# A change to a kernel

A Trainium2 kernel in Tile for eight cores. Each change is traced through the code before it is run; then its result is given, and at the end why.

## The inputs

From the reference program:

~~~python
D_MODEL = 1024
BATCH = 1
SEQ = 512
DEPTH = 1
HEAD_DIM = 64
N_HEADS_FOX = 8
N_HEADS_DSA = 8
N_IDX_HEADS = 8
IDX_DIM = 64
TOPK_MAX = 256
Q_BLOCK = 128
N_BUCKETS = 32
MAX_DISTANCE = 128
D_FF = 2816
EPS = 1e-6
NEG_INF = -1e30
FOX_W = N_HEADS_FOX * HEAD_DIM
DSA_W = N_HEADS_DSA * HEAD_DIM
IDX_Q_W = N_IDX_HEADS * IDX_DIM
IN_SPLITS = (FOX_W, FOX_W, FOX_W, N_HEADS_FOX,
             DSA_W, HEAD_DIM, HEAD_DIM,
             IDX_Q_W, IDX_DIM, N_IDX_HEADS,
             D_MODEL, D_MODEL)
IN_WIDTH = 3 * FOX_W + N_HEADS_FOX + DSA_W + 2 * HEAD_DIM + IDX_Q_W + IDX_DIM + N_IDX_HEADS + 2 * D_MODEL
kernel_name = "hybrid_fox_dsa_macaron_gated"
_drawn_inputs = setup_float32
def setup_float32(seed: int = 0) -> dict:
    key = jax.random.key(0)
    ks = jax.random.split(key, 24)
    f32 = jnp.float32
    def dense(k, fan_in, fan_out):
        return jax.random.normal(k, (fan_in, fan_out), f32) * fan_in ** -0.5
    def gain(k, n):
        return 1.0 + 0.02 * jax.random.normal(k, (n,), f32)
    return {
        "x": jax.random.normal(ks[0], (BATCH, SEQ, D_MODEL), f32),
        "ffn1_norm": gain(ks[1], D_MODEL),
        "ffn1_w_gate": dense(ks[2], D_MODEL, D_FF),
        "ffn1_w_up": dense(ks[3], D_MODEL, D_FF),
        "ffn1_w_down": dense(ks[4], D_FF, D_MODEL),
        "mix_norm": gain(ks[5], D_MODEL),
        "w_in": dense(ks[6], D_MODEL, IN_WIDTH),
        "b_forget": 1.0 + 0.1 * jax.random.normal(ks[7], (N_HEADS_FOX,), f32),
        "fox_q_norm": gain(ks[8], HEAD_DIM),
        "fox_k_norm": gain(ks[9], HEAD_DIM),
        "dsa_q_norm": gain(ks[10], HEAD_DIM),
        "dsa_k_norm": gain(ks[11], HEAD_DIM),
        "rel_bias": 0.5 * jax.random.normal(ks[12], (N_BUCKETS, N_HEADS_DSA), f32),
        "w_branch_a": dense(ks[13], FOX_W, D_MODEL),
        "w_branch_b": dense(ks[14], DSA_W, D_MODEL),
        "w_out": dense(ks[15], D_MODEL, D_MODEL),
        "ffn2_norm": gain(ks[16], D_MODEL),
        "ffn2_w_gate": dense(ks[17], D_MODEL, D_FF),
        "ffn2_w_up": dense(ks[18], D_MODEL, D_FF),
        "ffn2_w_down": dense(ks[19], D_FF, D_MODEL),
    }
def setup_float32(seed=0):
    import zlib
    import numpy as np
    out = dict(_drawn_inputs(seed))
    spreads = {}
    factors = {'ffn1_norm': 4.753,
     'mix_norm': 4.041,
     'b_forget': 4.808,
     'fox_q_norm': 8.0,
     'fox_k_norm': 8.0,
     'dsa_q_norm': 8.0,
     'dsa_k_norm': 8.0,
     'ffn2_norm': 7.522,
     'rel_bias': 3.072}
    for name, (base, spread) in spreads.items():
        noise = np.random.default_rng([zlib.crc32(name.encode()), seed]).standard_normal(out[name].shape)
        drawn = base * np.exp(spread * noise) if base else spread * noise
        out[name] = __import__('jax').numpy.asarray(drawn.astype(out[name].dtype))
    for name, factor in factors.items():
        out[name] = (out[name] * factor).astype(out[name].dtype)
    return out
def setup_inputs():
    return {k: jnp.asarray(v).astype(jnp.bfloat16) for k, v in setup_float32(0).items()}
~~~

## The kernel

This version passes the check below. Parts that the changes do not touch are left out, as marked.

~~~python
import math
from contextlib import ExitStack
import numpy as np
import ml_dtypes
from concourse import mybir
import concourse.bass as bass
dt = mybir.dt
A = mybir.AluOpType
AF = mybir.ActivationFunctionType
X = mybir.AxisListType.X
F32, F16, BF = dt.float32, dt.float16, dt.bfloat16
GROUPS = [list(range(8))]
AX = ("core_a", "core_b", "hbm")
EPS = 1e-6
WARM = 6
ET = mybir.EngineType
KO = (0, 2, 4, 6, 1, 3, 5, 7)
MT = [(0, 128), (128, 128), (256, 96)]
NEG = -1e30
def input_shard_spec():
    s = {}
    for n in ("ffn1", "ffn2"):
        s[n + "_w_gate"] = (None, AX)
        s[n + "_w_up"] = (None, AX)
        s[n + "_w_down"] = (AX, None)
    return s
def _bucket(rel):
    relf = np.maximum(rel, 1).astype(np.float32)
    large = 16 + (np.log(relf / np.float32(16)) / np.float32(math.log(8.0)) * np.float32(16)).astype(np.int32)
    large = np.minimum(large, 31)
    return np.where(rel < 16, rel, large)
def _consts(nc):
# ... lines 33 to 56 left out
    one = np.full((128, 128), 1 / 1024, np.float32)
    cb = np.concatenate([blk, dup[0], dup[1], one, sel.reshape(128, 512), flip], 1).astype(bf)
    swap = np.roll(eye, 64, axis=1)
    cf = np.concatenate([eye, np.ones((128, 128), np.float32), swap, one, 2 * eye], 1).astype(np.float32)
    q = np.arange(512).reshape(8, 64)
    k = np.arange(512)
    fm = np.where(k[None, None, :] <= q[:, :, None], 0.0, NEG)
    fm = np.concatenate([fm, fm], 1).astype(bf)
    im = np.zeros((8, 128, 256), np.float32)
    for s in range(2):
        key = ((2 * np.arange(4)[:, None] + s) * 64 + np.arange(64)[None, :]).reshape(-1)
        im[:, s * 64:s * 64 + 64, :] = np.where(key[None, None, :] <= q[:, :, None],
                                                -key[None, None, :] * 1e-36, NEG)
    return (nc.inline_tensor(eye.astype(bf), name="c_id"), nc.inline_tensor(oh[:33].astype(bf), name="c_oh"),
            nc.inline_tensor(cb, name="c_bf"), nc.inline_tensor(cf, name="c_f32"),
            nc.inline_tensor(fm, name="c_fm"), nc.inline_tensor(im, name="c_im"))
class Arena:
    def __init__(self, pool, limit):
        self.pool, self.limit, self.placed = pool, limit, []
    def __call__(self, name, shape, dtype, s, e):
        n = int(np.prod(shape[1:])) * {F32: 4, F16: 2, BF: 2}[dtype]
        n = (n + 31) // 32 * 32
        busy = sorted((o, o + m) for o, m, a, b in self.placed if not (b < s or e < a))
        off = 0
        for lo, hi in busy:
            if off + n <= lo:
                break
            off = max(off, hi)
        assert off + n <= self.limit, (name, off, n)
        self.placed.append((off, n, s, e))
        return self.pool.tile(list(shape), dtype, name=name, offset=off)
def kernel(tc, ins, outs):
    nc = tc.nc
    with tc.sbuf_pool(name="sb", bufs=1) as sb, tc.psum_pool(name="ps", bufs=1) as pp:
        _body(tc, nc, ins, outs, sb, pp)
def _body(tc, nc, ins, outs, sb, pp):
    V, S, G, T = nc.vector, nc.scalar, nc.gpsimd, nc.tensor
    al = Arena(sb, 206 * 1024)
    seq = [0]
    def bank(i):
        seq[0] += 1
        return pp.tile([128, 512], F32, name=f"bk{seq[0]}", tag=f"b{i}")
    def mm(o, l, r, start, stop):
        T.matmul(o, l, r, start=start, stop=stop, skip_group_check=True)
    d = {k: v[tuple([slice(None)] * len(v.shape))] for k, v in ins.items()}
    c_id, c_oh, c_bf, c_f32, c_fm, c_im = _consts(nc)
    xr = d["x"][0]
    w_idx = al("w_idx", [128, 8, 712], BF, 0, 4)
    w_mid = al("w_mid", [128, 8, 2056], BF, 0, 4)
    w_gat = [al(f"w_gat{i}", [128, 8, 1024], BF, 0, 4) for i in range(2)]
    idt = al("idt", [128, 128], BF, 0, 9)
    oht = al("oht", [33, 576], BF, 0, 0)
    cb = al("cb", [128, 1152], BF, 0, 9)
    cf = al("cf", [128, 640], F32, 0, 9)
    gcol = al("gcol", [128, 28], F32, 0, 9)
    qkg = al("qkg", [128, 2], F32, 0, 9)
    fmask = al("fmask", [128, 512], BF, 0, 5)
    imask = al("imask", [128, 256], F32, 0, 5)
    xoT = al("xoT", [128, 8, 64], F32, 0, 2)
    small = al("small", [128, 64], F32, 0, 9)
    x_sb = [al(f"x_sb{t}", [128, 1024], BF, 0, 0) for t in range(4)]
    wg = al("wg", [128, 8, 352], BF, 0, 0)
    wu = al("wu", [128, 8, 352], BF, 0, 0)
    wd = al("wd", [128, 3, 1024], BF, 0, 1)
    ident = idt[:]
    blk, dup0, dup1, ones_b = (cb[:, i * 128:(i + 1) * 128] for i in range(4))
    sel = cb[:, 512:1024]
    flip = cb[:, 1024:1152]
    identf, onesf, swapf, meanf, two_i = (cf[:, i * 128:(i + 1) * 128] for i in range(5))
    S.preload_act_table_set("exp_and_others")
    nc.scalar.dma_start(out=idt[:], in_=c_id[:, :])
# ... lines 128 to 131 left out
    for t in range(4):
        nc.sync.dma_start(out=x_sb[t][:], in_=xv[:, t, :])
    nc.sync.dma_start(out=wg[:], in_=d["ffn1_w_gate"].rearrange("(k p) f -> p k f", p=128))
    nc.sync.dma_start(out=wu[:], in_=d["ffn1_w_up"].rearrange("(k p) f -> p k f", p=128))
    nc.sync.dma_start(out=cf[:], in_=c_f32[:, :])
    bfb = al("bfb", [8, 1], BF, 0, 9)
    rb = al("rb", [64, 8], BF, 0, 0)
    G.memset(rb[:], 1.0)
    for i, n in enumerate(("mix_norm", "ffn2_norm")):
        G.dma_start(out=ng2[i * 8:(i + 1) * 8, :], in_=d[n].rearrange("(k p) -> k p", p=128))
    for i, n in enumerate(("fox_q_norm", "fox_k_norm", "dsa_q_norm", "dsa_k_norm")):
        G.dma_start(out=ng2[16 + i:17 + i, :].rearrange("o (a b) -> o a b", a=2),
                    in_=d[n].unsqueeze(0).unsqueeze(0).to_broadcast([1, 2, 64]))
    G.dma_start(out=bfb[:], in_=d["b_forget"].unsqueeze(1))
    G.dma_start(out=rb[0:32, :], in_=d["rel_bias"])
    pid = nc.sync.partition_id()
    xo = al("xo", [64, 1024], BF, 0, 1)
    nc.sync.dma_start(out=oht[:], in_=c_oh[:, bass.ds(448 - pid * 64, 576)])
    nc.sync.dma_start(out=xo[:], in_=xr[bass.ds(pid * 64, 64), :])
    for mt, (o, m) in enumerate(MT):
        nc.sync.dma_start(out=wd[0:m, mt, :], in_=d["ffn1_w_down"][o:o + m, :])
    wv = d["w_in"].rearrange("(k p) f -> p k f", p=128)
    nc.sync.dma_start(out=cb[:], in_=c_bf[:, :])
    nc.sync.dma_start(out=w_idx[:], in_=wv[:, :, 2056:2768])
    nc.sync.dma_start(out=imask[:], in_=c_im[bass.ds(pid, 1), :, :].rearrange("o p k -> (o p) k"))
    nc.sync.dma_start(out=fmask[:], in_=c_fm[bass.ds(pid, 1), :, :].rearrange("o p k -> (o p) k"))
    nc.sync.dma_start(out=w_mid[:], in_=wv[:, :, 0:2056])
    wa = al("wa", [128, 4, 1024], BF, 0, 6)
    wb = al("wb", [128, 4, 1024], BF, 2, 6)
    nc.sync.dma_start(out=wa[:], in_=d["w_branch_a"].rearrange("(k p) f -> p k f", p=128))
    bt0 = al("bt0", [128, 4, 512], BF, 0, 5)
    cl = al("cl", [40, 64], BF, 0, 4)
    offb = al("offb", [104, 8], BF, 0, 5)
# ... lines 165 to 168 left out
    with tc.manual_schedule(engines={ET.PE}):
# ... lines 170 to 173 left out
        for i in range(9):
            mm(b[:], zw[:, 0:128], zw, True, True)
        wikd = al("wikd", [128, 8, 128], BF, 0, 2)
        wdkd = al("wdkd", [128, 8, 128], BF, 0, 3)
        wiwd = al("wiwd", [128, 8, 128], BF, 0, 2)
        G.memset(wiwd[:], 0.0)
        G.tensor_copy(wiwd[:, :, 0:8], w_idx[:, :, 704:712])
        for hf in range(2):
            G.tensor_copy(wikd[:, :, hf * 64:hf * 64 + 64], w_idx[:, :, 640:704])
            G.tensor_copy(wdkd[:, :, hf * 64:hf * 64 + 64], w_idx[:, :, 0:64])
        qbdF = al("qbdF", [128, 4, 128], F16, 1, 5)
        qbdD = al("qbdD", [128, 4, 128], F16, 1, 5)
        G.memset(qbdF[:], 0.0)
        G.memset(qbdD[:], 0.0)
        b = bank(7)
        mm(b[:, 0:8], ng1[:], ident[0:8, 0:8], True, True)
        V.tensor_copy(gcol[:, 0:8], b[:, 0:8])
        hi = [al(f"hi{k}", [128, 512], F16, 0, 0) for k in range(8)]
        lo = [al(f"lo{k}", [128, 512], F16, 0, 0) for k in range(8)]
        sq_j = al("sq_j", [128, 1024], BF, 0, 0)
        ss = small[:, 0:4]
        rs4 = small[:, 4:8]
        mhalf = small[:, 8:12]
        epsc = small[:, 12:13]
        G.memset(mhalf, -0.5)
        G.memset(epsc, EPS)
        for t in range(4):
            if t % 2 == 0:
                S.activation(out=sq_j[:], in_=x_sb[t][:], func=AF.Square, accum_out=ss[:, t:t + 1])
            else:
                V.tensor_tensor_reduce(out=sq_j2[:], in0=x_sb[t][:], in1=x_sb[t][:], scale=1.0, scalar=0.0, op0=A.mult, op1=A.add,
                                       accum_out=ss[:, t:t + 1])
        pts = []
        for i in range(4):
            seq[0] += 1
            pts.append(pp.tile([128, 1024], BF, name=f"pt{i}", tag=f"b{3 + i}"))
# ... lines 210 to 213 left out
        for k in KO:
            src = pts[k // 2][:, (k % 2) * 512:(k % 2) * 512 + 512]
            S.activation(out=hi[k][:], in_=src, func=AF.Copy, scale=gcol[:, k:k + 1])
            V.scalar_tensor_tensor(out=lo[k][:], in0=src, scalar=gcol[:, k:k + 1], in1=hi[k][:], op0=A.mult, op1=A.subtract)
        ms4 = small[:, 16:20]
        V.tensor_scalar(out=ms4, in0=ss, scalar1=1.0 / 1024, scalar2=EPS, op0=A.mult, op1=A.add)
        G.tensor_tensor(out=rs4, in0=ms4, in1=mhalf, op=A.pow)
        R1f = al("R1f", [128, 512], F32, 0, 0)
        tsb = al("tsb", [8, 576], BF, 0, 0)
        def between1(mt):
            if mt == 0:
                rb_ = bank(5)
                for t in range(4):
                    dg = al(f"dg{t}", [128, 128], F32, 0, 0)
                    V.tensor_scalar(out=dg[:], in0=identf, scalar1=rs4[:, t:t + 1], scalar2=None, op0=A.mult)
                    mm(rb_[:, t * 128:(t + 1) * 128], onesf, dg[:], True, True)
                S.copy(R1f[:], rb_[:])
                b = bank(6)
                mm(b[0:8, :], rb[0:33, :], oht[:, 0:512], True, True)
                V.tensor_copy(tsb[:, 0:512], b[0:8, :])
                b = bank(6)
                mm(b[0:8, 0:64], rb[0:33, :], oht[:, 512:576], True, True)
                V.tensor_copy(tsb[:, 512:576], b[0:8, 0:64])
            if mt == 1:
                b = bank(5)
                mm(b[:, 0:20], ng2[:], ident[0:20, 0:20], True, True)
                V.tensor_copy(gcol[:, 8:28], b[:, 0:20])
                V.scalar_tensor_tensor(out=qkg[:, 0:1], in0=gcol[:, 24:25], scalar=0.125, in1=gcol[:, 25:26], op0=A.mult, op1=A.mult)
                V.scalar_tensor_tensor(out=qkg[:, 1:2], in0=gcol[:, 26:27], scalar=0.125, in1=gcol[:, 27:28], op0=A.mult, op1=A.mult)
                b = bank(6)
                for k in range(8):
                    mm(b[:, k * 64:(k + 1) * 64], xo[:, k * 128:(k + 1) * 128], ident[0:64, 0:64], True, True)
                V.tensor_copy(xoT[:].rearrange("p k t -> p (k t)"), b[:])
        ah = [al(f"ah{i}", [128, 512], F16, 0, 1) for i in range(3)]
        aL = [al(f"aL{i}", [128, 512], F16, 0, 1) for i in range(3)]
        tg = [al(f"tg{i}", [128, 512], F32, 0, 1) for i in range(2)]
        tt = [al(f"tt{i}", [128, 512], F32, 0, 1) for i in range(2)]
        tcn = [al(f"tc{i}", [128, 512], F32, 0, 1) for i in range(2)]
        tanhs = []
        def ep1(mt, m, pg, pu):
            i = mt % 2
            g, t_, c = tg[i][0:m, :], tt[i][0:m, :], tcn[i][0:m, :]
            a = t_
            V.tensor_tensor(out=g, in0=pg[0:m, :], in1=R1f[0:m, :], op=A.mult)
            tanhs.append(S.activation(out=t_, in_=g, func=AF.Tanh, scale=0.5))
            V.tensor_tensor(out=c, in0=pu[0:m, :], in1=R1f[0:m, :], op=A.mult)
            V.tensor_tensor(out=c, in0=c, in1=g, op=A.mult)
            V.scalar_tensor_tensor(out=a, in0=t_, scalar=1.0, in1=c, op0=A.add, op1=A.mult)
            S.copy(ah[mt][0:m, :], a)
            V.tensor_tensor(out=aL[mt][0:m, :], in0=a, in1=ah[mt][0:m, :], op=A.subtract)
        gb = [[bank(i) for i in ((0, 1), (2, 7))[mt]] for mt in range(2)]
        def half(mt, w, src, first):
            o, m = MT[mt]
            for k in KO:
                mm(gb[mt][w][0:m, :], (wg, wu)[w][:, k, o:o + m], src[k][:], first and k == KO[0], not first and k == KO[7])
        for w in range(2):
            for k in KO:
                for mt in range(2):
                    mm(gb[mt][w][:], (wg, wu)[w][:, k, mt * 128:mt * 128 + 128], hi[k][:], k == 0, False)
        between1(0)
        for mt in range(2):
            for w in range(2):
                half(mt, w, lo, False)
            if mt:
                between1(1)
            ep1(mt, 128, *gb[mt])
        gb.append([bank(3), bank(4)])
        for w in range(2):
            half(2, w, hi, True)
            half(2, w, lo, False)
        ep1(2, MT[2][1], *gb[2])
    tscr = nc.dram_tensor("tscr", [8, 576], BF)
    with tc.manual_schedule(engines={ET.SP}):
        nc.sync.dma_start(out=tscr[:, :], in_=tsb[:])
        nc.sync.dma_start(out=wa[:], in_=d["w_branch_a"].rearrange("(k p) f -> p k f", p=128))
        for h in range(8):
            src = tscr[h:h + 1, 0:512]
            src = bass.AP(src.tensor, src.offset, [[1, 64], [1, 512]])
            nc.sync.dma_start(out=bt0[(h % 2) * 64:(h % 2) * 64 + 64, h // 2, :], in_=src)
        nc.sync.dma_start(out=w_gat[0][:], in_=wv[:, :, 2768:3792])
    Q = [al(f"Q{i}", [128, 8, 128 if i < 3 else 64], F32, 0, 1) for i in range(5)]
    IKA = al("IKA", [128, 8, 128], F16, 0, 4)
    KA = al("KA", [128, 8, 320], F16, 0, 5)
    VA = al("VA", [128, 4, 576], F16, 0, 5)
    CUM = al("CUM", [40, 8, 64], BF, 0, 5)
    P = [al(f"P{i}", [128, 8, 128 if i < 3 else 64], F32, 1, 1) for i in range(5)]
    x1T = al("x1T", [128, 8, 64], F32, 1, 6)
    xg = al("xg", [128, 8, 64], F32, 1, 2)
    xh = al("xh", [128, 8, 64], F16, 1, 4)
    xl = al("xl", [128, 8, 64], F16, 1, 2)
    sq = al("sq", [128, 8, 64], F32, 1, 2)
    with tc.collective(replica_groups=GROUPS, shared_outs=[t[:] for t in Q] + [IKA[:], KA[:], VA[:], CUM[:]], sems=9) as cc:
        def xch(i, o, src, **kw):
            n = cc.remote_dma_broadcast_einops(o, src, remote_sem=cc.sems[i], **kw)
            cc.wait_inc(cc.sems[i], n, acquire=[o])
        def fin(ct, b):
            n = ct // 2 if ct < 6 else ct - 3
            o = P[n][:].rearrange("p s (c t) -> p s c t", c=2)[:, :, ct % 2, :] if ct < 6 else P[n][:]
            S.copy(o, b[:].rearrange("p (s t) -> p s t", s=8))
            if ct % 2 or ct == 6:
                xch(n, Q[n][:], P[n][:], rearrange="R p S f -> S p R f")
        def down(ct, b, mts):
            for mt in mts:
                m = MT[mt][1]
                for ps_, a in enumerate((ah, aL)):
                    mm(b[:], wd[0:m, mt, ct * 128:(ct + 1) * 128], a[mt][0:m, :], mt == 0 and ps_ == 0, mt == 2 and ps_ == 1)
        with tc.manual_schedule(engines={ET.PE}):
            bs = [bank(i) for i in (0, 1, 2, 7)]
            for ct in range(4):
                down(ct, bs[ct], (0, 1))
            for ct in range(4):
                down(ct, bs[ct], (2,))
                fin(ct, bs[ct])
            for ct in range(4, 8):
                b = bank((5, 6, 3, 4)[ct - 4])
                down(ct, b, (0, 1, 2))
                fin(ct, b)
        wo = al("wo", [128, 8, 1024], BF, 2, 6)
        wg2 = al("wg2", [128, 8, 352], BF, 2, 7)
        wu2 = al("wu2", [128, 8, 352], BF, 2, 7)
        wd2 = al("wd2", [128, 3, 1024], BF, 2, 8)
        def late(after, *loads):
            for t, _, _ in loads:
                G.tensor_copy(t, after)
            for _, o, i in loads:
                nc.sync.dma_start(out=o, in_=i)
        wo_v = d["w_out"].rearrange("(k p) f -> p k f", p=128)
        late(Q[4][0:1, 0, 0:1], (wo[0:1, 0, 0:1], wo[:, 0:4, :], wo_v[:, 0:4, :]))
        def late_v():
            late(VA[0:1, 0, 0:1], (w_gat[1][0:1, 0, 0:1], w_gat[1][:], wv[:, :, 3792:4816]),
                 (wo[0:1, 4, 0:1], wo[:, 4:8, :], wo_v[:, 4:8, :]),
                 (wb[0:1, 0, 0:1], wb[:], d["w_branch_b"].rearrange("(k p) f -> p k f", p=128)),
                 (wg2[0:1, 0, 0:1], wg2[:], d["ffn2_w_gate"].rearrange("(k p) f -> p k f", p=128)),
                 (wu2[0:1, 0, 0:1], wu2[:], d["ffn2_w_up"].rearrange("(k p) f -> p k f", p=128)),
                 *((wd2[0:1, mt, 0:1], wd2[0:m, mt, :], d["ffn2_w_down"][o:o + m, :]) for mt, (o, m) in enumerate(MT)))
        def middle():
            bI, bM, bK = bank(0), bank(4), bank(1)
            CH = ((0, 2), (2, 4), (4, 6), (6, 7), (7, 8))
            fl = lambda t, ch: t[:, CH[ch][0]:CH[ch][1], :].rearrange("p c t -> p (c t)")
            def red(ch):
                V.tensor_reduce(out=fl(xg, ch), in_=Q[ch][:].rearrange("p r f -> p f r"), axis=X, op=A.add)
            def resid(ch):
                V.scalar_tensor_tensor(out=fl(x1T, ch), in0=fl(xg, ch), scalar=0.25, in1=fl(xoT, ch), op0=A.mult, op1=A.add)
            def high(ch, eng):
                for k in range(*CH[ch]):
                    if eng is V:
                        V.tensor_scalar(out=xh[:, k, :], in0=x1T[:, k, :], scalar1=gcol[:, 8 + k:9 + k], scalar2=None, op0=A.mult)
                    else:
                        S.activation(out=xh[:, k, :], in_=x1T[:, k, :], func=AF.Copy, scale=gcol[:, 8 + k:9 + k])
            def low(ch):
                for k in range(*CH[ch]):
                    V.scalar_tensor_tensor(out=xl[:, k, :], in0=x1T[:, k, :], scalar=gcol[:, 8 + k:9 + k], in1=xh[:, k, :],
                                           op0=A.mult, op1=A.subtract)
            def square(ch):
                S.activation(out=fl(sq, ch), in_=fl(x1T, ch), func=AF.Square)
# ... lines 369 to 389 left out
            for ch in range(5):
                ks = range(*CH[ch])
                for pi, h in enumerate((xh, xl)):
                    for k in ks:
                        mm(bK[:, 0:64], wikd[:, k, :], h[:, k, :], k == 0 and pi == 0, k == 7 and pi == 1)
                    if pi == 0:
                        for k in ks:
                            mm(bM[:, 0:64], meanf, sq[:, k, :], k == 0, k == 7)
                for pi, h in enumerate((xh, xl)):
                    for k in ks:
                        for j in range(4):
                            mm(bI[:, j * 64:(j + 1) * 64], w_idx[:, k, 128 + j * 128:256 + j * 128], h[:, k, :],
                               k == 0 and pi == 0 and j == 0, k == 7 and pi == 1)
                        mm(bI[:, 320:384], wiwd[:, k, :], h[:, k, :], False, k == 7 and pi == 1)
            S.activation(out=lnr[:], in_=bM[:, 0:64], func=AF.Ln, bias=epsc)
            S.activation(out=R1[:], in_=lnr[:], func=AF.Exp, scale=-0.5)
            V.tensor_scalar(out=epr[:], in0=bM[:, 0:64], scalar1=EPS, scalar2=8 * EPS, op0=A.add, op1=A.mult)
            V.tensor_tensor(out=ikf[:], in0=bK[:, 0:64], in1=R1[:], op=A.mult)
            V.tensor_copy(ikx[:, 0:64], ikf[:])
            V.tensor_tensor(out=ikx[:, 64:128], in0=ikf[:], in1=ikx[:, 0:64], op=A.subtract)
            xch(5, IKA[:], ikx[:], repeat="R p f -> S p R f")
            S.copy(iqh[:], bI[:, 0:256])
            V.tensor_copy(iwr[:], bI[0:8, 320:384].unsqueeze(1).to_broadcast([8, 2, 64]))
            V.tensor_tensor(out=iql[:], in0=bI[:, 0:256], in1=iqh[:], op=A.subtract)
            bW, bKK, bQ, bV = bank(6), bank(2), bank(5), bank(3)
            for k in range(8):
                mm(bW[0:8, 64:128], w_mid[:, k, 1536:1544], xh[:, k, :], k == 0, k == 7)
            for k in range(8):
                mm(bKK[:, 256:320], wdkd[:, k, :], xh[:, k, :], k == 0, k == 7)
            for j in range(4):
                for k in range(8):
                    mm(bKK[:, j * 64:(j + 1) * 64], w_mid[:, k, 512 + j * 128:640 + j * 128], xh[:, k, :], k == 0, k == 7)
            mm(bW[:, 448:456], iwr[:].rearrange("p a t -> p (a t)"), identf[0:8, 0:8], True, True)
            mm(bW[0:64, 200:201], R1[0:1, :], onesf[0:1, 0:1], True, True)
            V.tensor_copy(bfc, bfb[:])
            V.tensor_tensor(out=zf[:], in0=bW[0:8, 64:128], in1=R1[0:8, :], op=A.mult)
            V.tensor_copy(wq[:], bW[:, 448:456])
            V.tensor_copy(R1c, bW[0:64, 200:201])
            V.tensor_scalar(out=zf[:], in0=zf[:], scalar1=bfc, scalar2=None, op0=A.add)
            V.scalar_tensor_tensor(out=za[:], in0=zf[:], scalar=-1.0, in1=zf[:], op0=A.mult, op1=A.max)
# ... lines 430 to 460 left out
            heads = [(g, r, jj) for g in range(2) for jj in range(2) for r in range(2)]
            for n, (g, r, jj) in enumerate(heads):
                h = 2 * (2 * g + jj) + r
                src = rl[2 * g + r][:, jj * 256:jj * 256 + 256]
                w = wq[:, h:h + 1]
                if n == 1:
                    V.tensor_scalar(out=wk[:], in0=src, scalar1=w, scalar2=None, op0=A.mult)
                else:
                    o = (acc, wk)[n % 2]
                    V.scalar_tensor_tensor(out=o[:], in0=src, scalar=w, in1=imask[:] if n == 0 else o[:],
                                           op0=A.mult, op1=A.add)
            V.tensor_tensor(out=acc[:], in0=acc[:], in1=wk[:], op=A.add)
            def topk(r):
                src = acc if r == 0 else wk
                V.max(srt[:, r * 8:r * 8 + 8], src[:])
                if r < 15:
                    V.match_replace(out=wk[:], in_to_replace=srt[:, r * 8:r * 8 + 8], in_values=src[:], imm_value=-3e38)
            for c0, w0 in ((0, 0), (256, 1544)):
                for j in range(4):
                    for k in range(8):
                        mm(bQ[:, c0 + j * 64:c0 + j * 64 + 64], w_mid[:, k, w0 + j * 128:w0 + j * 128 + 128], xh[:, k, :], k == 0, k == 7)
            S.activation(out=qsq[:], in_=bQ[:], func=AF.Square)
            for k in range(4):
                mm(bV[0:64, :], xh[:, k, :], w_mid[:, k, 1024:1536], k == 0, False)
            b7q = bank(6)
            mm(b7q[:].rearrange("p (a t) -> p a t", t=64), ones_b, e8(8), True, False)
            mm(b7q[:], blk, qsq[:], False, True)
            for k in range(4, 8):
                mm(bV[0:64, :], xh[:, k, :], w_mid[:, k, 1024:1536], False, k == 7)
            for gi in range(2):
                c = slice(gi * 256, gi * 256 + 256)
                S.activation(out=tq[:, c], in_=bQ[:, c], func=AF.Copy, scale=qkg[:, gi:gi + 1])
            bDv = bank(4)
            for k in range(8):
                mm(bDv[0:64, 128:192], xh[:, k, :], w_idx[:, k, 64:128], k == 0, k == 7)
            S.activation(out=rq[:], in_=b7q[:], func=AF.Ln)
            S.activation(out=rq[:], in_=rq[:], func=AF.Exp, scale=-0.5)
            S.activation(out=vx[:, 0:512], in_=bV[0:64, :], func=AF.Copy, scale=R1c)
            S.activation(out=vx[:, 512:576], in_=bDv[0:64, 128:192], func=AF.Copy, scale=R1c)
            xch(7, VA[:], vx[:], repeat="R (s i) f -> S (R i) s f", sizes=dict(s=4))
            S.preload_act_table_set("exp_and_others")
            topk(0)
            topk(1)
            V.tensor_tensor_scan(out=off[:, 1:9], data0=onesf[0:40, 0:8], data1=CUM[:, :, 63], initial=0.0, op0=A.mult, op1=A.add)
            V.tensor_copy(offb[0:40, :], off[:, 0:8])
            V.tensor_tensor(out=offb[64:104, :], in0=off[:, 0:8], in1=offb[0:40, :], op=A.subtract)
            for gi, o in enumerate((qbdF, qbdD)):
                for hf in range(2):
                    h = slice(hf * 64, hf * 64 + 64)
                    c = slice(gi * 256, gi * 256 + 256)
                    G.tensor_tensor(out=o[h, :, hf * 64:hf * 64 + 64], in0=tq[h, c].rearrange("p (a t) -> p a t", t=64),
                                    in1=rq[h, c].rearrange("p (a t) -> p a t", t=64), op=A.mult)
            late_v()
            def gate(i, bi):
                b = bank(bi)
                for ct in range(8):
                    for k in range(8):
                        mm(b[:, ct * 64:(ct + 1) * 64], w_gat[i][:, k, ct * 128:(ct + 1) * 128], xn[:, k, :], k == 0, k == 7)
                return b
            def gate_tanh(i, b):
                S.activation(out=eg[i][:], in_=b[:], func=AF.Tanh, scale=0.5)
            bg0 = gate(0, 1)
            st = {}
            SB = (7, 0, 7, 0, 7, 0, 6, 3)
            TB = (6, 3, 6, 3, 5, 7, 0, 5)
            def scores(n):
                b = st[n] = bank(SB[n])
                kd, j = n // 4, n % 4
                qb = qbdF if kd == 0 else qbdD
                kk = KA[:, :, j * 64:(j + 1) * 64] if kd == 0 else KA[:, :, 256:320]
                mm(b[:].rearrange("p (r t) -> p r t", r=8), qb[:, j, :], kk, True, False)
                if kd == 0:
                    mm(b[:], sel[0:40, j * 128:(j + 1) * 128], CUM[:].rearrange("p r t -> p (r t)"), False, False)
                    mm(b[:].rearrange("p (r t) -> p r t", r=8), sel[0:104, j * 128:(j + 1) * 128],
                       offb[:].unsqueeze(2).to_broadcast([104, 8, 64]), False, True)
                else:
                    mm(b[:], flip, bt0[:, j, :], False, False)
            def choose(n):
                for s, dp in enumerate((dup0, dup1)):
                    mm(st[n][:].rearrange("p (a b t) -> p a b t", b=2, t=64)[:, :, s, :], dp,
                       msel[:].rearrange("p (a t) -> p a t", a=4), False, s == 1)
            def top(n):
                kd, j, i = n // 4, n % 4, n % 4
                if kd == 0:
                    V.tensor_tensor_reduce(out=L[i][:], in0=st[n][:], in1=fmask[:], scale=-1.0,
                                           scalar=3e38, op0=A.add, op1=A.min, accum_out=stt[:, n, 0:1])
                else:
                    V.tensor_reduce(out=stt[:, n, 0:1], in_=st[n][:], axis=X, op=A.max, negate=True)
                S.activation(out=Pm[i][:].rearrange("p (s r i) -> p r s i", s=4, r=8),
                             in_=(L[i] if kd == 0 else st[n])[:].rearrange("p (r s i) -> p r s i", s=4, r=8), func=AF.Exp,
                             scale=-1.0 if kd == 0 else 1.0, bias=stt[:, n, 0:1], accum_out=stt[:, n, 1:2])
            def diag(n, eng):
                V.reciprocal(out=stt[:, n, 1:2], in_=stt[:, n, 1:2])
                eng.tensor_scalar(out=dgs[n % 4][:], in0=identf, scalar1=stt[:, n, 1:2], scalar2=None, op0=A.mult)
            def trans(n):
                i = n % 4
                b = st[n, "t"] = bank(TB[n])
                for s in range(4):
                    mm(b[:, s * 128:(s + 1) * 128], Pm[i][:, s * 128:(s + 1) * 128], dgs[i][:], True, True)
            def ptev(n, eng):
                (V.tensor_copy if eng is V else S.copy)(PT[n % 4][:], st[n, "t"][:])
            def pvm(n, bo):
                kd, j, i = n // 4, n % 4, n % 4
                for hf in range(2):
                    c0 = (2 * j + hf) * 64 if kd == 0 else 512
                    for s in range(4):
                        mm(bo[hf * 64:hf * 64 + 64, j * 64:(j + 1) * 64], VA[:, s, c0:c0 + 64],
                           PT[i][:, s * 128 + hf * 64:s * 128 + hf * 64 + 64], s == 0, s == 3)
            def branch(i, b, w, cts):
                for ct in cts:
                    for k in range(4):
                        mm(b[:, ct * 64:(ct + 1) * 64], w[:, k, ct * 128:(ct + 1) * 128], oTs[i][:, k * 64:(k + 1) * 64], k == 0, k == 3)
# ... lines 573 to 660 left out
        def out_proj(i, hf, ks):
            for c in range(4):
                ct = 4 * hf + c
                for k in ks:
                    mm(bO[hf][:, c * 64:(c + 1) * 64], wo[:, k, ct * 128:(ct + 1) * 128], mg[i][:, k, :], False, i == 1 and k == 7)
# ... lines 666 to 669 left out
        ikx = al("ikx", [128, 128], F16, 2, 3)
# ... lines 671 to 679 left out
        R1c = small[0:64, 20:21]
# ... lines 681 to 691 left out
        kx = al("kx", [128, 320], F16, 3, 4)
        vx = al("vx", [64, 576], F16, 3, 4)
        rq = al("rq", [128, 512], F32, 3, 4)
        rd = al("rd", [128, 320], F32, 3, 5)
# ... lines 696 to 698 left out
        L = [al(f"L{i}", [128, 512], F32, 4, 5) for i in range(4)]
        Pm = [al(f"Pm{i}", [128, 512], F16, 4, 5) for i in range(4)]
        PT = [al(f"PT{i}", [128, 512], F16, 4, 5) for i in range(4)]
        dgs = [al(f"dgs{i}", [128, 128], F16, 4, 5) for i in range(4)]
        stt = al("stt", [128, 8, 4], F32, 4, 5)
        oTs = [al(f"oTs{i}", [128, 256], F16, 4, 6) for i in range(2)]
        with tc.issue_after(tanhs[-1].ins):
            tbl = S.preload_act_table_set("natural_log_exp_and_others")
        with tc.manual_schedule(engines={ET.PE, ET.DVE, ET.Activation, ET.Pool, ET.SP}), tc.issue_after(tbl.ins):
            middle()
    HA = [al(f"HA{i}", [128, 8, 256], F16, 5, 7) for i in range(2)]
    R2A = al("R2A", [128, 8, 64], F32, 5, 7)
    X2N = al("X2N", [128, 4, 128], F16, 5, 8)
    Q2 = [al(f"Q2{i}", [128, 8, 128], F16, 5, 8) for i in range(4)]
    OU = [al(f"OU{i}", [128, 8, 128], BF, 5, 8) for i in range(4)]
# ... lines 714 to 717 left out
    R2o = al("R2o", [128, 64], F32, 6, 7)
    with tc.collective(replica_groups=GROUPS, shared_outs=[t[:] for t in HA + [R2A, X2N] + Q2 + OU], sems=12) as cc:
        def xch(i, o, src, **kw):
            n = cc.remote_dma_broadcast_einops(o, src, remote_sem=cc.sems[i], **kw)
            cc.wait_inc(cc.sems[i], n, acquire=[o])
        man = ExitStack()
        es = ExitStack()
        man.enter_context(tc.manual_schedule(engines={ET.PE}))
# ... lines 726 to 739 left out
        S.activation(out=R2o[:], in_=b[:, 0:64], func=AF.Ln, bias=epsc)
# ... lines 741 to 758 left out
        def ep2(mt, m, pg, pu):
            i = mt % 2
            g, t_, c = ug[i][0:m, :], ut[i][0:m, :], uc[i][0:m, :]
            V.tensor_tensor(out=g, in0=pg[0:m, :], in1=R2f[0:m, :], op=A.mult)
            S.activation(out=t_, in_=g, func=AF.Tanh, scale=0.5)
            V.tensor_tensor(out=c, in0=pu[0:m, :], in1=g, op=A.mult)
            V.scalar_tensor_tensor(out=a2[mt][0:m, :], in0=t_, scalar=1.0, in1=c, op0=A.add, op1=A.mult)
        gu = {mt: [bank(i) for i in ((0, 1), (2, 7), (3, 4))[mt]] for mt in range(3)}
        rtok = small[:, 48:52]
        def gu_mm(mt, ks, inner):
            o, m = MT[mt]
            order = [(k, w) for k in ks for w in range(2)] if inner else [(k, w) for w in range(2) for k in ks]
            for k, w in order:
                mm(gu[mt][w][0:m, :], (wg2, wu2)[w][:, k, o:o + m], hv[k // 4][:, k % 4], k == 0, k == 7)
# ... lines 773 to 786 left out
        banks = {}
        def down2(s, mts):
            if s not in banks:
                p = ((5, 6), (0, 1), (2, 7), (3, 4))[s]
                banks[s] = (bank(p[0]), bank(p[1]))
            for mt in mts:
                m = MT[mt][1]
                lh = a2[mt][0:m, s * 128:(s + 1) * 128]
                for hf in range(2):
                    mm(banks[s][hf][:], lh, wd2[0:m, mt, hf * 512:(hf + 1) * 512], mt == 0, mt == 2)
        def send(s):
            V.tensor_scalar(out=P2[s][:, 0:512], in0=banks[s][0][:], scalar1=rtok[:, s:s + 1], scalar2=None, op0=A.mult)
            S.activation(out=P2[s][:, 512:1024], in_=banks[s][1][:], func=AF.Copy, scale=rtok[:, s:s + 1])
            xch(3 + s, Q2[s][:], P2[s][:].rearrange("p (S c) -> p S c", S=8), rearrange="R p S c -> S p R c")
        def total(s):
            b = bank(5 + s % 2)
            mm(b[:, 0:128], ident, X2N[:, s, :], True, False)
            for r in range(8):
                mm(b[:, 0:128], ident, Q2[s][:, r, :], False, r == 7)
            S.activation(out=os_[s][:], in_=b[:, 0:128], func=AF.Copy, scale=0.25)
            xch(7 + s, OU[s][:], os_[s][:], repeat="R p c -> S p R c")
            nc.sync.dma_start(out=outs[0][0].rearrange("(r s i) d -> r s i d", r=8, s=4)[:, s, :, :],
                              in_=OU[s][:].rearrange("p r c -> p (r c)"))
# ... lines 810 to 821 left out
~~~

## The check

Each version is built for the chip and then run in the instruction-level simulator with its race detector on. The run must end, and the outputs must be finite and agree with the reference within bounds. A version can fail by a data race, a semaphore race, a deadlock, NaN or inf, wrong values, a read of memory that it has not written, or a refusal by the build. The simulator fills memory that was never written with NaN and refuses most reads of bytes that still belong to an earlier tile. Tile gives a tile its slot at its first write; tiles of one tag take their slots in the order in which the code first writes them, while other ready work may be reordered; a deadlock over slots is found when the kernel is built. The race detector takes semaphore waits and drains, with what follows from them, as order. Queue order serves between TensorE's matmuls and transposes, except in the row-tile case below; on another engine it does not order a compute instruction's write after an earlier compute instruction's read, whatever the distance. It also counts as data races, when nothing orders them, two engines on one PSUM bank and 32-partition quadrant, reads included; two matmuls from different row tiles of one tiling mode into one bank and quadrant; and two Pool instructions in which different Q7 cores both read or both write the same 16 partitions, the cores being counted from each operand's start partition. A wait on an engine's compute instruction covers its earlier compute instructions. Most reads of SBUF or PSUM bytes last written under another tensor's name are refused, padding included.

## Change 1, to the kernel above

~~~diff
--- before.py
+++ after.py
@@ -8,7 +8,7 @@
 A = mybir.AluOpType
 AF = mybir.ActivationFunctionType
 X = mybir.AxisListType.X
-F32, F16, BF = dt.float32, dt.float16, dt.bfloat16
+F32, F16, BF, FR = dt.float32, dt.float16, dt.bfloat16, dt.float32r
 GROUPS = [list(range(8))]
 AX = ("core_a", "core_b", "hbm")
 EPS = 1e-6
@@ -74,7 +74,7 @@
     def __init__(self, pool, limit):
         self.pool, self.limit, self.placed = pool, limit, []
     def __call__(self, name, shape, dtype, s, e):
-        n = int(np.prod(shape[1:])) * {F32: 4, F16: 2, BF: 2}[dtype]
+        n = int(np.prod(shape[1:])) * {F32: 4, FR: 4, F16: 2, BF: 2}[dtype]
         n = (n + 31) // 32 * 32
         busy = sorted((o, o + m) for o, m, a, b in self.placed if not (b < s or e < a))
         off = 0
@@ -103,7 +103,7 @@
     xr = d["x"][0]
     w_idx = al("w_idx", [128, 8, 712], BF, 0, 4)
     w_mid = al("w_mid", [128, 8, 2056], BF, 0, 4)
-    w_gat = [al(f"w_gat{i}", [128, 8, 1024], BF, 0, 4) for i in range(2)]
+    w_gat = [al(f"w_gat{i}", [128, 8, 1024], BF, 2, 4) for i in range(2)]
     idt = al("idt", [128, 128], BF, 0, 9)
     oht = al("oht", [33, 576], BF, 0, 0)
     cb = al("cb", [128, 1152], BF, 0, 9)
@@ -132,8 +132,8 @@
     for t in range(4):
         nc.sync.dma_start(out=x_sb[t][:], in_=xv[:, t, :])
     nc.sync.dma_start(out=wg[:], in_=d["ffn1_w_gate"].rearrange("(k p) f -> p k f", p=128))
+    nc.sync.dma_start(out=cf[:], in_=c_f32[:, :])
     nc.sync.dma_start(out=wu[:], in_=d["ffn1_w_up"].rearrange("(k p) f -> p k f", p=128))
-    nc.sync.dma_start(out=cf[:], in_=c_f32[:, :])
     bfb = al("bfb", [8, 1], BF, 0, 9)
     rb = al("rb", [64, 8], BF, 0, 0)
     G.memset(rb[:], 1.0)
@@ -155,10 +155,8 @@
     nc.sync.dma_start(out=w_idx[:], in_=wv[:, :, 2056:2768])
     nc.sync.dma_start(out=imask[:], in_=c_im[bass.ds(pid, 1), :, :].rearrange("o p k -> (o p) k"))
     nc.sync.dma_start(out=fmask[:], in_=c_fm[bass.ds(pid, 1), :, :].rearrange("o p k -> (o p) k"))
-    nc.sync.dma_start(out=w_mid[:], in_=wv[:, :, 0:2056])
-    wa = al("wa", [128, 4, 1024], BF, 0, 6)
+    wa = al("wa", [128, 4, 1024], BF, 2, 6)
     wb = al("wb", [128, 4, 1024], BF, 2, 6)
-    nc.sync.dma_start(out=wa[:], in_=d["w_branch_a"].rearrange("(k p) f -> p k f", p=128))
     bt0 = al("bt0", [128, 4, 512], BF, 0, 5)
     cl = al("cl", [40, 64], BF, 0, 4)
     offb = al("offb", [104, 8], BF, 0, 5)
@@ -181,15 +179,12 @@
         for hf in range(2):
             G.tensor_copy(wikd[:, :, hf * 64:hf * 64 + 64], w_idx[:, :, 640:704])
             G.tensor_copy(wdkd[:, :, hf * 64:hf * 64 + 64], w_idx[:, :, 0:64])
-        qbdF = al("qbdF", [128, 4, 128], F16, 1, 5)
-        qbdD = al("qbdD", [128, 4, 128], F16, 1, 5)
-        G.memset(qbdF[:], 0.0)
-        G.memset(qbdD[:], 0.0)
         b = bank(7)
         mm(b[:, 0:8], ng1[:], ident[0:8, 0:8], True, True)
         V.tensor_copy(gcol[:, 0:8], b[:, 0:8])
-        hi = [al(f"hi{k}", [128, 512], F16, 0, 0) for k in range(8)]
-        lo = [al(f"lo{k}", [128, 512], F16, 0, 0) for k in range(8)]
+        hi = [al(f"hi{k}", [128, 512], FR, 0, 0) for k in range(8)]
+        wr = [al(f"wr{i}", [128, 8, 352], FR, 0, 0) for i in range(2)]
+        wdr = al("wdr", [128, 3, 1024], FR, 0, 1)
         sq_j = al("sq_j", [128, 1024], BF, 0, 0)
         ss = small[:, 0:4]
         rs4 = small[:, 4:8]
@@ -203,6 +198,9 @@
             else:
                 V.tensor_tensor_reduce(out=sq_j2[:], in0=x_sb[t][:], in1=x_sb[t][:], scale=1.0, scalar=0.0, op0=A.mult, op1=A.add,
                                        accum_out=ss[:, t:t + 1])
+        ms4 = small[:, 16:20]
+        V.tensor_scalar(out=ms4, in0=ss, scalar1=1.0 / 1024, scalar2=EPS, op0=A.mult, op1=A.add)
+        G.tensor_tensor(out=rs4, in0=ms4, in1=mhalf, op=A.pow)
         pts = []
         for i in range(4):
             seq[0] += 1
@@ -214,10 +212,11 @@
         for k in KO:
             src = pts[k // 2][:, (k % 2) * 512:(k % 2) * 512 + 512]
             S.activation(out=hi[k][:], in_=src, func=AF.Copy, scale=gcol[:, k:k + 1])
-            V.scalar_tensor_tensor(out=lo[k][:], in0=src, scalar=gcol[:, k:k + 1], in1=hi[k][:], op0=A.mult, op1=A.subtract)
-        ms4 = small[:, 16:20]
-        V.tensor_scalar(out=ms4, in0=ss, scalar1=1.0 / 1024, scalar2=EPS, op0=A.mult, op1=A.add)
-        G.tensor_tensor(out=rs4, in0=ms4, in1=mhalf, op=A.pow)
+            (G if k % 2 else V).tensor_copy(wr[0][:, k, :], wg[:, k, :])
+        for k in range(8):
+            (G if k % 2 else V).tensor_copy(wr[1][:, k, :], wu[:, k, :])
+        for mt, (o, m) in enumerate(MT):
+            S.copy(wdr[0:m, mt, :], wd[0:m, mt, :])
         R1f = al("R1f", [128, 512], F32, 0, 0)
         tsb = al("tsb", [8, 576], BF, 0, 0)
         def between1(mt):
@@ -231,7 +230,7 @@
                 b = bank(6)
                 mm(b[0:8, :], rb[0:33, :], oht[:, 0:512], True, True)
                 V.tensor_copy(tsb[:, 0:512], b[0:8, :])
-                b = bank(6)
+                b = bank(4)
                 mm(b[0:8, 0:64], rb[0:33, :], oht[:, 512:576], True, True)
                 V.tensor_copy(tsb[:, 512:576], b[0:8, 0:64])
             if mt == 1:
@@ -244,8 +243,7 @@
                 for k in range(8):
                     mm(b[:, k * 64:(k + 1) * 64], xo[:, k * 128:(k + 1) * 128], ident[0:64, 0:64], True, True)
                 V.tensor_copy(xoT[:].rearrange("p k t -> p (k t)"), b[:])
-        ah = [al(f"ah{i}", [128, 512], F16, 0, 1) for i in range(3)]
-        aL = [al(f"aL{i}", [128, 512], F16, 0, 1) for i in range(3)]
+        ah = [al(f"ah{i}", [128, 512], FR, 0, 1) for i in range(3)]
         tg = [al(f"tg{i}", [128, 512], F32, 0, 1) for i in range(2)]
         tt = [al(f"tt{i}", [128, 512], F32, 0, 1) for i in range(2)]
         tcn = [al(f"tc{i}", [128, 512], F32, 0, 1) for i in range(2)]
@@ -253,44 +251,40 @@
         def ep1(mt, m, pg, pu):
             i = mt % 2
             g, t_, c = tg[i][0:m, :], tt[i][0:m, :], tcn[i][0:m, :]
-            a = t_
             V.tensor_tensor(out=g, in0=pg[0:m, :], in1=R1f[0:m, :], op=A.mult)
             tanhs.append(S.activation(out=t_, in_=g, func=AF.Tanh, scale=0.5))
             V.tensor_tensor(out=c, in0=pu[0:m, :], in1=R1f[0:m, :], op=A.mult)
             V.tensor_tensor(out=c, in0=c, in1=g, op=A.mult)
-            V.scalar_tensor_tensor(out=a, in0=t_, scalar=1.0, in1=c, op0=A.add, op1=A.mult)
-            S.copy(ah[mt][0:m, :], a)
-            V.tensor_tensor(out=aL[mt][0:m, :], in0=a, in1=ah[mt][0:m, :], op=A.subtract)
+            V.scalar_tensor_tensor(out=ah[mt][0:m, :], in0=t_, scalar=1.0, in1=c, op0=A.add, op1=A.mult)
         gb = [[bank(i) for i in ((0, 1), (2, 7))[mt]] for mt in range(2)]
-        def half(mt, w, src, first):
-            o, m = MT[mt]
+        def part(mts, w):
             for k in KO:
-                mm(gb[mt][w][0:m, :], (wg, wu)[w][:, k, o:o + m], src[k][:], first and k == KO[0], not first and k == KO[7])
-        for w in range(2):
-            for k in KO:
-                for mt in range(2):
-                    mm(gb[mt][w][:], (wg, wu)[w][:, k, mt * 128:mt * 128 + 128], hi[k][:], k == 0, False)
+                for mt in mts:
+                    o, m = MT[mt]
+                    mm(gb[mt][w][0:m, :], wr[w][:, k, o:o + m], hi[k][:], k == KO[0], k == KO[7])
+        part((0, 1), 0)
+        part((0,), 1)
         between1(0)
-        for mt in range(2):
-            for w in range(2):
-                half(mt, w, lo, False)
-            if mt:
-                between1(1)
-            ep1(mt, 128, *gb[mt])
+        ep1(0, 128, *gb[0])
+        part((1,), 1)
+        between1(1)
+        ep1(1, 128, *gb[1])
         gb.append([bank(3), bank(4)])
-        for w in range(2):
-            half(2, w, hi, True)
-            half(2, w, lo, False)
+        part((2,), 0)
+        part((2,), 1)
         ep1(2, MT[2][1], *gb[2])
     tscr = nc.dram_tensor("tscr", [8, 576], BF)
     with tc.manual_schedule(engines={ET.SP}):
         nc.sync.dma_start(out=tscr[:, :], in_=tsb[:])
-        nc.sync.dma_start(out=wa[:], in_=d["w_branch_a"].rearrange("(k p) f -> p k f", p=128))
+        nc.sync.dma_start(out=w_mid[:, :, 512:1024], in_=wv[:, :, 512:1024])
         for h in range(8):
             src = tscr[h:h + 1, 0:512]
             src = bass.AP(src.tensor, src.offset, [[1, 64], [1, 512]])
             nc.sync.dma_start(out=bt0[(h % 2) * 64:(h % 2) * 64 + 64, h // 2, :], in_=src)
-        nc.sync.dma_start(out=w_gat[0][:], in_=wv[:, :, 2768:3792])
+    qbdF = al("qbdF", [128, 4, 128], F16, 1, 5)
+    qbdD = al("qbdD", [128, 4, 128], F16, 1, 5)
+    G.memset(qbdF[:], 0.0)
+    G.memset(qbdD[:], 0.0)
     Q = [al(f"Q{i}", [128, 8, 128 if i < 3 else 64], F32, 0, 1) for i in range(5)]
     IKA = al("IKA", [128, 8, 128], F16, 0, 4)
     KA = al("KA", [128, 8, 320], F16, 0, 5)
@@ -309,25 +303,23 @@
         def fin(ct, b):
             n = ct // 2 if ct < 6 else ct - 3
             o = P[n][:].rearrange("p s (c t) -> p s c t", c=2)[:, :, ct % 2, :] if ct < 6 else P[n][:]
-            S.copy(o, b[:].rearrange("p (s t) -> p s t", s=8))
+            (V.tensor_copy if ct % 2 else S.copy)(o, b[:].rearrange("p (s t) -> p s t", s=8))
             if ct % 2 or ct == 6:
                 xch(n, Q[n][:], P[n][:], rearrange="R p S f -> S p R f")
         def down(ct, b, mts):
             for mt in mts:
                 m = MT[mt][1]
-                for ps_, a in enumerate((ah, aL)):
-                    mm(b[:], wd[0:m, mt, ct * 128:(ct + 1) * 128], a[mt][0:m, :], mt == 0 and ps_ == 0, mt == 2 and ps_ == 1)
+                mm(b[:], wdr[0:m, mt, ct * 128:(ct + 1) * 128], ah[mt][0:m, :], mt == 0, mt == 2)
         with tc.manual_schedule(engines={ET.PE}):
-            bs = [bank(i) for i in (0, 1, 2, 7)]
-            for ct in range(4):
+            bs = [bank(i) for i in (5, 6, 0, 1, 2, 7, 3, 4)]
+            for ct in range(6):
                 down(ct, bs[ct], (0, 1))
-            for ct in range(4):
+            for ct in range(6):
                 down(ct, bs[ct], (2,))
                 fin(ct, bs[ct])
-            for ct in range(4, 8):
-                b = bank((5, 6, 3, 4)[ct - 4])
-                down(ct, b, (0, 1, 2))
-                fin(ct, b)
+            for ct in range(6, 8):
+                down(ct, bs[ct], (0, 1, 2))
+                fin(ct, bs[ct])
         wo = al("wo", [128, 8, 1024], BF, 2, 6)
         wg2 = al("wg2", [128, 8, 352], BF, 2, 7)
         wu2 = al("wu2", [128, 8, 352], BF, 2, 7)
@@ -338,14 +330,19 @@
             for _, o, i in loads:
                 nc.sync.dma_start(out=o, in_=i)
         wo_v = d["w_out"].rearrange("(k p) f -> p k f", p=128)
-        late(Q[4][0:1, 0, 0:1], (wo[0:1, 0, 0:1], wo[:, 0:4, :], wo_v[:, 0:4, :]))
+        for c in ((1536, 2056), (0, 512)):
+            late(P[4][0:1, 0, 0:1], (w_mid[0:1, 0, c[0]:c[0] + 1], w_mid[:, :, c[0]:c[1]], wv[:, :, c[0]:c[1]]))
         def late_v():
-            late(VA[0:1, 0, 0:1], (w_gat[1][0:1, 0, 0:1], w_gat[1][:], wv[:, :, 3792:4816]),
-                 (wo[0:1, 4, 0:1], wo[:, 4:8, :], wo_v[:, 4:8, :]),
-                 (wb[0:1, 0, 0:1], wb[:], d["w_branch_b"].rearrange("(k p) f -> p k f", p=128)),
-                 (wg2[0:1, 0, 0:1], wg2[:], d["ffn2_w_gate"].rearrange("(k p) f -> p k f", p=128)),
-                 (wu2[0:1, 0, 0:1], wu2[:], d["ffn2_w_up"].rearrange("(k p) f -> p k f", p=128)),
-                 *((wd2[0:1, mt, 0:1], wd2[0:m, mt, :], d["ffn2_w_down"][o:o + m, :]) for mt, (o, m) in enumerate(MT)))
+            S.copy(w_gat[0][0:1, 0, 0:1], vx[0:1, 0:1])
+            loads = [(w_gat[0][:], wv[:, :, 2768:3792]),
+                     (wa[:], d["w_branch_a"].rearrange("(k p) f -> p k f", p=128)),
+                     (w_gat[1][:], wv[:, :, 3792:4816]), (wo[:], wo_v),
+                     (wb[:], d["w_branch_b"].rearrange("(k p) f -> p k f", p=128)),
+                     (wg2[:], d["ffn2_w_gate"].rearrange("(k p) f -> p k f", p=128)),
+                     (wu2[:], d["ffn2_w_up"].rearrange("(k p) f -> p k f", p=128))]
+            loads += [(wd2[0:m, mt, :], d["ffn2_w_down"][o:o + m, :]) for mt, (o, m) in enumerate(MT)]
+            for o, i in loads:
+                nc.sync.dma_start(out=o, in_=i)
         def middle():
             bI, bM, bK = bank(0), bank(4), bank(1)
             CH = ((0, 2), (2, 4), (4, 6), (6, 7), (7, 8))
@@ -408,6 +405,8 @@
             V.tensor_copy(ikx[:, 0:64], ikf[:])
             V.tensor_tensor(out=ikx[:, 64:128], in0=ikf[:], in1=ikx[:, 0:64], op=A.subtract)
             xch(5, IKA[:], ikx[:], repeat="R p f -> S p R f")
+            V.tensor_copy(w_mid[0:1, 0, 1024:1025], ikx[0:1, 64:65])
+            nc.sync.dma_start(out=w_mid[:, :, 1024:1536], in_=wv[:, :, 1024:1536])
             S.copy(iqh[:], bI[:, 0:256])
             V.tensor_copy(iwr[:], bI[0:8, 320:384].unsqueeze(1).to_broadcast([8, 2, 64]))
             V.tensor_tensor(out=iql[:], in0=bI[:, 0:256], in1=iqh[:], op=A.subtract)
@@ -475,29 +474,28 @@
                 V.max(srt[:, r * 8:r * 8 + 8], src[:])
                 if r < 15:
                     V.match_replace(out=wk[:], in_to_replace=srt[:, r * 8:r * 8 + 8], in_values=src[:], imm_value=-3e38)
+            for k in range(8):
+                mm(bV[0:64, :], xh[:, k, :], w_mid[:, k, 1024:1536], k == 0, k == 7)
+            bDv = bank(4)
+            for k in range(8):
+                mm(bDv[0:64, 128:192], xh[:, k, :], w_idx[:, k, 64:128], k == 0, k == 7)
+            S.activation(out=vx[:, 0:512], in_=bV[0:64, :], func=AF.Copy, scale=R1c)
+            S.activation(out=vx[:, 512:576], in_=bDv[0:64, 128:192], func=AF.Copy, scale=R1c)
+            late_v()
+            xch(7, VA[:], vx[:], repeat="R (s i) f -> S (R i) s f", sizes=dict(s=4))
             for c0, w0 in ((0, 0), (256, 1544)):
                 for j in range(4):
                     for k in range(8):
                         mm(bQ[:, c0 + j * 64:c0 + j * 64 + 64], w_mid[:, k, w0 + j * 128:w0 + j * 128 + 128], xh[:, k, :], k == 0, k == 7)
             S.activation(out=qsq[:], in_=bQ[:], func=AF.Square)
-            for k in range(4):
-                mm(bV[0:64, :], xh[:, k, :], w_mid[:, k, 1024:1536], k == 0, False)
             b7q = bank(6)
             mm(b7q[:].rearrange("p (a t) -> p a t", t=64), ones_b, e8(8), True, False)
             mm(b7q[:], blk, qsq[:], False, True)
-            for k in range(4, 8):
-                mm(bV[0:64, :], xh[:, k, :], w_mid[:, k, 1024:1536], False, k == 7)
             for gi in range(2):
                 c = slice(gi * 256, gi * 256 + 256)
                 S.activation(out=tq[:, c], in_=bQ[:, c], func=AF.Copy, scale=qkg[:, gi:gi + 1])
-            bDv = bank(4)
-            for k in range(8):
-                mm(bDv[0:64, 128:192], xh[:, k, :], w_idx[:, k, 64:128], k == 0, k == 7)
             S.activation(out=rq[:], in_=b7q[:], func=AF.Ln)
             S.activation(out=rq[:], in_=rq[:], func=AF.Exp, scale=-0.5)
-            S.activation(out=vx[:, 0:512], in_=bV[0:64, :], func=AF.Copy, scale=R1c)
-            S.activation(out=vx[:, 512:576], in_=bDv[0:64, 128:192], func=AF.Copy, scale=R1c)
-            xch(7, VA[:], vx[:], repeat="R (s i) f -> S (R i) s f", sizes=dict(s=4))
             S.preload_act_table_set("exp_and_others")
             topk(0)
             topk(1)
@@ -510,7 +508,6 @@
                     c = slice(gi * 256, gi * 256 + 256)
                     G.tensor_tensor(out=o[h, :, hf * 64:hf * 64 + 64], in0=tq[h, c].rearrange("p (a t) -> p a t", t=64),
                                     in1=rq[h, c].rearrange("p (a t) -> p a t", t=64), op=A.mult)
-            late_v()
             def gate(i, bi):
                 b = bank(bi)
                 for ct in range(8):
@@ -704,7 +701,7 @@
         oTs = [al(f"oTs{i}", [128, 256], F16, 4, 6) for i in range(2)]
         with tc.issue_after(tanhs[-1].ins):
             tbl = S.preload_act_table_set("natural_log_exp_and_others")
-        with tc.manual_schedule(engines={ET.PE, ET.DVE, ET.Activation, ET.Pool, ET.SP}), tc.issue_after(tbl.ins):
+        with tc.manual_schedule(engines={ET.PE, ET.DVE, ET.Activation, ET.SP}), tc.issue_after(tbl.ins):
             middle()
     HA = [al(f"HA{i}", [128, 8, 256], F16, 5, 7) for i in range(2)]
     R2A = al("R2A", [128, 8, 64], F32, 5, 7)
~~~

### Trace

1. Hunks in order.
- `FR` name; Arena size 4 for `FR`.
- `w_gat` lifetime 0..4 becomes 2..4; `wa` 0..6 becomes 2..6. The whole-`w_mid` load and both early `wa` loads go; `cf` loads before `wu`.
- `qbdF/qbdD` allocation and memsets move after the SP block.
- `hi`, `ah` become FR; `lo`, `aL` go; new `wr[2]`, `wdr`. `ms4`/`rs4` move up.
- `between1(0)`: last bank 6 becomes 4. FFN1 matmuls are single-pass; `part` replaces `half`.
- SP block loads `w_mid[512:1024]`; `late` loads 1536:2056 and 0:512 behind `P[4]`; `middle` loads 1024:1536 behind `ikx`.
- `fin` alternates V and S; `down` uses `wdr`; bank list is 5,6,0,1,2,7,3,4.
- `late_v` has one token on `w_gat[0]`; it and `xch(7)` move ahead of bQ. bV is one unbroken group. Pool leaves the manual schedule.

2. Who writes FR bytes before they are read? `hi[k]` by `S.activation(out=hi[k][:]`, k over all eight of KO. `wr[0]` slice k is written in the same loop (V for 0,2,4,6; Pool for 1,3,5,7), `wr[1]` in `range(8)`. `wdr[0:m, mt, :]` has m = 128,128,96, and `down` reads `wdr[0:m, mt, ...]` with the same m. `ah[2][0:96]` is written and read with 96. Nothing unwritten is read. Weights are bf16, exact in four bytes.

3. Operand legality. Both matmul operands are FR, each produced by an instruction whose output is declared FR. Moving width is 512 and output is one bank of fp32, which the Trainium skill's PSUM page gives as the limit. Pool's wr copies touch SBUF only. Columns o:o+m are 0:128, 128:256, 256:352, inside 352. Whether the builder adds further FR rules is not shown.

4. Accumulation flags. In `part((0,1),0)` the first trip k=0 has start for mt 0 and mt 1, in banks 0 and 2; k=7 stops both. `part((0,),1)` uses bank 1, `part((1,),1)` bank 7, mt 2 banks 3 and 4. No two open groups share a bank. In `down`, mt 0 starts and mt 2 stops; between them six groups are open, in six different banks. These close.

5. Slot order by tag, by the printed lines and through b7q. b4: pts[1], the tsb bank, gb[2][1], bs[7], bM, bDv. b5: pts[2], rb_, between1(1), bs[0], bQ. b6: pts[3], tsb, the xoT bank, bs[1], bW, b7q. Does a first write wait on something behind it on PE? ct=0 into bank 5 needs V's `gcol` copy from between1(1); ct=2 into bank 0 needs ep1(0)'s readers; ct=6 and 7 need ep1(2), and the earlier `down(ct, bs[ct], (2,))` already needs `ah[2]`. All of these depend on earlier PE work. bDv's bank 4 needs the bM readers, printed earlier. No cycle.

6. `w_mid` coverage. Pieces 512:1024, 1536:2056, 0:512, 1024:1536 make 0:2056. Readers: 1536:1544; 512+j*128 to 1024; 1024:1536; 0:512; 1544 to 2056. Each waits on its own DMA. Tokens write one element that the DMA then overwrites, an ordinary write-after-write dependency. The token source `P[4]` is written by `fin(7)`: ct=7, n=4. The `ikx[0:1, 64:65]` source is written two lines above.

7. Could the SP order deadlock? DMA 1024:1536 waits on V's token on `ikx`, which needs bK, bM and R1, from `wikd`, `w_idx` and `meanf`, with no `w_mid`. The late pieces wait on P[4] only. `late_v` waits on `S.copy(w_gat[0][0:1, 0, 0:1], vx[0:1, 0:1])`; vx needs bV, hence 1024:1536, earlier on SP. The remaining loads need only stage 0 and 1 tiles gone, such as wr and hi. Q's last printed readers are the `red` calls, before late_v. `xch(7)` sits behind, and nothing printed ahead needs VA. No cycle in the printed lines.

8. Does dropping the tokens for wo, wb and so on leave a write over old bytes? Each tile takes its bytes at its first write, here the DMA itself, after the earlier holders are released. Q's arrivals are awaited by `cc.wait_inc(..., acquire=[o])` before `red`. That orders remote writes ahead of reuse.

9. Space. Stage 0 change in bytes: w_gat -32768, wa -8192, lo -8192, qbd -2048, hi +8192, wr +22528, wdr +12288, aL/ah 0: -8192. First fit over the printed allocations alone: w_gat lands at 44288..77056, and oht, x_sb, wg, wu, wd and xo fill that hole to about 73120. wa and wb sit near 86.7K to 103.1K and take seven of the hi tiles plus sq_j. wr, wdr, R1f, ah, tg/tt/tcn and the dg tiles run to about 170.3K, Q to 186.7K, CUM to about 199.5K, of 210944. Left-out small tiles shift this a little; slack before them is about 11 KB. From stage 2 on the sizes are those of before; the left-out allocations keep the total from being formed.

10. qbd memsets against the later Pool writes. `G.memset(qbdF[:], 0.0)` starts at partition 0, so core 4 writes 64-79; `G.tensor_tensor(out=o[h...` at partition 64 has core 0 write 64-79. Same Pool queue, different cores, which the skill's GPSIMD page says queue order does not fence. Is there a wait? The memset stands ahead of the Pool token for w_mid[0:512]; the SP DMA waits on that token, PE's bQ on the DMA, ACT's tq on bQ, and Pool's tensor_tensor on tq. If Pool keeps that order, a wait on the token covers the memset. The memset needs only stage 0 tiles gone, the token needs P[4], so it is ready earlier. Tile also sees the overlapping write itself. Ordered.

11. Pool no longer manual: may its work reorder harmfully? Its printed work has tracked operands. Lines 430 to 460 and 573 to 660 may hold more and are not seen.

12. fin on two engines: ct=0 by S, ct=1 by V into disjoint halves of P[0], different banks; xch follows both. ct=6 by S sends P[3], ct=7 by V sends P[4]. No shared bank.

13. bV: formerly split 0-3 and 4-7 around b7q, now k=0 start and k=7 stop, the same sum. R1c is copied earlier by V. The vx activations use Copy, filler in every table set, so their move ahead of Ln needs no other table.

14. Values. fp16 hi plus lo gave about 22 bits. One FR pass may round to less; the Trainium skill does not state the precision of float32r matmuls. FFN1 feeds x1T and then the top-k index, whose near ties are the sensitive spot, though the index keeps xh plus xl. A deviation enters through 0.25·FFN1 added to x, and summation averages it. Flipped ties would exchange keys of nearly equal index score. This remains the open doubt.

15. Weighing: slots, waits and coverage close. The riskiest new access is the `late_v` loads over stage 0 and 1 bytes without tokens, closed by the release of those tiles and the SP order behind the vx token. The leftover risks are FR precision and unseen Pool lines. The forecast is a pass.

Verdict before the run: it passes the check (chance of passing: 70 in 100).

### Result

The version passed the check.

## Why change 1 passed

A near version deadlocked:

~~~text
concourse.bass_interp.DeadlockException: Deadlock detected!
Tile wr0_203 (needed by I-252, InstTensorCopy from kernel.py::219) is waiting for a slot of tag 'offset=113568 bytes=11264 bufs=1 align_bytes=32' of pool 'sb' (bufs=1); live tiles on the bytes of that tag's free slots: qbdD_189, qbdF_188.
If tiles on the same bytes must be live at the same time, give one of them other bytes, for example with offset= or a larger ring window.
Core 0, ins I-293, InstMatmult from kernel.py::100 deadlocked waiting for instruction I-252, InstTensorCopy from kernel.py::219 to complete in instruction I-293
[cut]
~~~

From that version to this one:

~~~diff
--- before.py
+++ after.py
@@ -180,8 +180,4 @@
             G.tensor_copy(wikd[:, :, hf * 64:hf * 64 + 64], w_idx[:, :, 640:704])
             G.tensor_copy(wdkd[:, :, hf * 64:hf * 64 + 64], w_idx[:, :, 0:64])
-        qbdF = al("qbdF", [128, 4, 128], F16, 1, 5)
-        qbdD = al("qbdD", [128, 4, 128], F16, 1, 5)
-        G.memset(qbdF[:], 0.0)
-        G.memset(qbdD[:], 0.0)
         b = bank(7)
         mm(b[:, 0:8], ng1[:], ident[0:8, 0:8], True, True)
@@ -286,4 +282,8 @@
             src = bass.AP(src.tensor, src.offset, [[1, 64], [1, 512]])
             nc.sync.dma_start(out=bt0[(h % 2) * 64:(h % 2) * 64 + 64, h // 2, :], in_=src)
+    qbdF = al("qbdF", [128, 4, 128], F16, 1, 5)
+    qbdD = al("qbdD", [128, 4, 128], F16, 1, 5)
+    G.memset(qbdF[:], 0.0)
+    G.memset(qbdD[:], 0.0)
     Q = [al(f"Q{i}", [128, 8, 128 if i < 3 else 64], F32, 0, 1) for i in range(5)]
     IKA = al("IKA", [128, 8, 128], F16, 0, 4)
~~~

The weak place is byte sharing across lifetimes. `Arena` treats `qbdF`/`qbdD` (1 to 5) and `wr` (0 to 0) as never live together, so they may get the same bytes. A tile takes its slot at its first write.

In the near version the memsets stand before `(G if k % 2 else V).tensor_copy(wr[0][:, k, :], wg[:, k, :])`. The message says `wr0` waits for 11264 bytes (8·352·4) at offset 113568, held live by `qbdF` and `qbdD`. Those tiles are read in `scores`, which needs the exchanged keys, hence `down`, `ah`, the FFN1 matmuls and `wr`: a cycle. I-293 waits for I-252; it is likely the first matmul reading `wr[0]`.

This version issues the memsets after the SP block, behind every `wr` write. `qbd` may still share bytes with `wr`, but now waits for the FFN1 matmuls, which need no `qbd`.

The early memsets also stood in the kernel before change 1. There `wr` did not exist and `w_gat` ran 0 to 4; first fit likely put `qbdF` on `oht` and `qbdD` on `wg`, both first written earlier in the code. The rule comes from the check's text and the message. FR precision also sufficed in the simulator.

On a chip. No chip run of this version is shown, and a pass in the simulator leaves that open.

The trace in hindsight. The forecast was right. The `qbdF`/`qbdD` figure in step 9 is false, though nothing rests on it. Steps 5 and 7 decided it by finding no cycle over banks and the SP queue, but they did not ask in which order tiles sharing SBUF bytes are first written. Step 10 came closest: "The memset needs only stage 0 tiles gone" is true here, and it is what makes the moved lines safe, yet the step used it for core order only and never named `wr` as a possible sharer. Step 15 therefore picked `late_v` as the riskiest access instead. Step 9's items do add up to -8192, but `qbdF`/`qbdD` have lifetime 1 to 5 before and after, so their -2048 is no stage 0 change in `Arena`; without it stage 0 changes by -6144. The pass settles, in the simulator, step 14's doubt about one FR pass. Steps 7, 9, 11 and 15 leaned partly on left-out lines.

To carry over. When a change adds an early-lifetime tile, or moves a later-lifetime one, in an arena that reuses bytes by declared lifetime, check that the first writes on shared bytes come in lifetime order in the code. An early memset of the later tile can hold the bytes that its own readers' producers still need.
